# A change to a kernel

A Trainium2 kernel in Tile. Each change is traced through the code before it is run; then its result is given, and at the end why.

## The inputs

From the reference program:

~~~python
D_MODEL = 1024
BATCH = 1
SEQ = 2048
DEPTH = 1
CHUNK = 64
D_MIX = D_MODEL
HEAD_DIM = 64
ATT_WIDTH = 3 * D_MIX // 8
ATT_HEADS = ATT_WIDTH // HEAD_DIM
ATT_PAST_CHUNKS = 8
ATT_BAND = (ATT_PAST_CHUNKS + 1) * CHUNK
REL_CLIP = 128
ML_WIDTH = 3 * D_MIX // 8
ML_HEADS = ML_WIDTH // HEAD_DIM
CONV_WIDTH = 4
GLA_WIDTH = D_MIX - ATT_WIDTH - ML_WIDTH
GLA_HEADS = 4
GLA_DV = GLA_WIDTH // GLA_HEADS
GLA_DK = GLA_DV // 2
GLA_KW = GLA_HEADS * GLA_DK
GLA_RANK = 16
GLA_TAU = 16.0
IN_SPLITS = (ATT_WIDTH, ATT_WIDTH, ATT_WIDTH, ATT_WIDTH,
             ML_WIDTH, ML_WIDTH, ML_WIDTH, ML_WIDTH, ML_HEADS, ML_HEADS, ML_WIDTH,
             GLA_KW, GLA_KW, GLA_WIDTH, GLA_RANK, GLA_WIDTH)
D_IN = sum(IN_SPLITS)
EPS = 1e-6
NEG = -1e30
kernel_name = "hymba_chunk_attn_mlstm_gla_trunk"
_drawn_inputs = setup_inputs
def setup_inputs(seed: int = 0) -> dict:
    key = jax.random.key(seed)
    ks = jax.random.split(key, 12)
    f32 = jnp.float32
    x = jax.random.normal(ks[0], (BATCH, SEQ, D_MODEL), f32)
    norm_g = 1.0 + 0.1 * jax.random.normal(ks[1], (DEPTH, D_MODEL), f32)
    w_in = jax.random.normal(ks[2], (DEPTH, D_MODEL, D_IN), f32) * D_MODEL ** -0.5
    f_bias = jnp.broadcast_to(jnp.linspace(3.0, 6.0, ML_HEADS, dtype=f32), (DEPTH, ML_HEADS))
    i_bias = 0.1 * jax.random.normal(ks[3], (DEPTH, ML_HEADS), f32)
    b_gates = jnp.concatenate([i_bias, f_bias + 0.1 * jax.random.normal(ks[4], (DEPTH, ML_HEADS), f32)], axis=-1)
    conv_w = jax.random.normal(ks[5], (DEPTH, CONV_WIDTH, 2 * ML_WIDTH), f32) * CONV_WIDTH ** -0.5
    w_alpha = jax.random.normal(ks[6], (DEPTH, GLA_RANK, GLA_KW), f32) * GLA_RANK ** -0.5
    b_alpha = 0.1 * jax.random.normal(ks[7], (DEPTH, GLA_KW), f32)
    rel_bias = 0.1 * jax.random.normal(ks[8], (DEPTH, ATT_HEADS, 2 * REL_CLIP + 1), f32)
    ml_norm_g = 1.0 + 0.1 * jax.random.normal(ks[9], (DEPTH, ML_WIDTH), f32)
    gla_norm_g = 1.0 + 0.1 * jax.random.normal(ks[10], (DEPTH, GLA_WIDTH), f32)
    k_out, k_fin = jax.random.split(ks[11])
    w_out = jax.random.normal(k_out, (DEPTH, D_MIX, D_MODEL), f32) * D_MIX ** -0.5
    final_g = 1.0 + 0.1 * jax.random.normal(k_fin, (D_MODEL,), f32)
    return {"x": x, "norm_g": norm_g, "w_in": w_in, "b_gates": b_gates, "conv_w": conv_w,
            "w_alpha": w_alpha, "b_alpha": b_alpha, "rel_bias": rel_bias, "ml_norm_g": ml_norm_g,
            "gla_norm_g": gla_norm_g, "w_out": w_out, "final_g": final_g}
def setup_inputs(seed=0):
    import zlib
    import numpy as np
    out = dict(_drawn_inputs(seed))
    spreads = {}
    factors = {'b_alpha': 4.268, 'rel_bias': 22.3, 'ml_norm_g': 3.071}
    for name, (base, spread) in spreads.items():
        noise = np.random.default_rng([zlib.crc32(name.encode()), seed]).standard_normal(out[name].shape)
        drawn = base * np.exp(spread * noise) if base else spread * noise
        out[name] = __import__('jax').numpy.asarray(drawn.astype(out[name].dtype))
    for name, factor in factors.items():
        out[name] = (out[name] * factor).astype(out[name].dtype)
    return out
~~~

## The kernel

This version passes the check below. Parts that the changes do not touch are left out, as marked.

~~~python
from contextlib import ExitStack
import concourse.bass as bass
import concourse.tile as tile
from concourse import mybir
from concourse.masks import make_identity
from concourse._compat import with_exitstack
FP32 = mybir.dt.float32
FR = mybir.dt.float32r
AF = mybir.ActivationFunctionType
ALU = mybir.AluOpType
AX = mybir.AxisListType
PSUM = bass.MemoryType.PSUM
DRAM = bass.MemoryType.DRAM
P = 128
D = 1024
KT = D // P
QT = 512
ST = 256
L = 128
NC = QT // L
AH, MH, GH = 6, 6, 4
EPS = 1e-6
NEG = -1e30
AHEAD = 1500
G0 = 96
class Flow:
    def __init__(self):
        self.t = 0.0
        self.chains = {}
        self.idle = []
    def start(self, name, gen):
        assert name not in self.chains, name
        self.chains[name] = [gen, self.t]
    def step(self, name):
        c = self.chains[name]
        try:
            pe, gap = next(c[0])
        except StopIteration:
            del self.chains[name]
            return
        self.t += pe
        c[1] = self.t + gap
    def piece(self, us):
        self.t += us
        for n in list(self.chains):
            if n in self.chains and self.chains[n][1] <= self.t:
                self.step(n)
    def need(self, name):
        while name in self.chains:
            n = min(self.chains, key=lambda m: self.chains[m][1])
            if self.chains[n][1] > self.t:
                self.idle.append((name, n, self.chains[n][1] - self.t))
                self.t = self.chains[n][1]
            self.step(n)
    finish = need
def run_all(gen):
    for _ in gen:
        pass
def merge(a, b, na, nb):
    acc = 0
    live = True
    while a is not None or b is not None:
        if a is not None and (b is None or acc <= 0):
            acc += nb
            try:
                next(a)
                yield
            except StopIteration:
                a = None
        elif b is not None:
            acc -= na
            try:
                next(b)
                yield
            except StopIteration:
                b = None
def spread(a, na, b, nb):
    run_all(merge(a, b, na, nb))
def f32(ap):
    return ap.bitcast(FP32)
@with_exitstack
def trunk_kernel(ctx: ExitStack, tc: tile.TileContext, xT, x, w_f, w_t, w_o, w_gates, norm_g, conv_w,
                 gate_sel, one_row, bias, ml_g, gla_g, final_g, out):
    nc = tc.nc
    S = x.shape[0]
    NQ = S // QT
    dram = ctx.enter_context(tc.tile_pool(name="dram", bufs=1, space=DRAM))
    const = ctx.enter_context(tc.tile_pool(name="const", bufs=1))
    q_d = dram.tile([AH // 2, 2, P, S], FP32, name="q_d")
    k_d = dram.tile([AH, 2, 64, S], FP32, name="k_d")
    v_d = dram.tile([AH, S, P], FP32, name="v_d")
    ga_d = dram.tile([P, 3, S], FP32, name="ga_d")
    y_d = dram.tile([NQ, P, KT, QT], FP32, name="y_d")
    ident = const.tile([P, P], FP32, name="ident")
    make_identity(nc, ident)
    ones = const.tile([P, P], FP32, name="ones")
    nc.vector.memset(ones, 1.0)
    mhalf = const.tile([P, 16], FP32, name="mhalf")
    nc.vector.memset(mhalf, -0.5)
    turn = {"n": 0}
    def other():
        turn["n"] += 1
        return nc.gpsimd if turn["n"] % 3 == 0 else nc.vector
    ctx.enter_context(tc.manual_schedule(engines={mybir.EngineType.PE}))
    flow = Flow()
    psum_i = ctx.enter_context(tc.tile_pool(name="psum_i", bufs=2, space=PSUM))
    pg_ = ctx.enter_context(ExitStack())
    wring = pg_.enter_context(tc.tile_pool(name="wring", bufs=5))
    wraws = pg_.enter_context(tc.tile_pool(name="wraws", bufs=2))
    xs = pg_.enter_context(tc.tile_pool(name="xs", bufs=KT))
    ev = pg_.enter_context(tc.tile_pool(name="ev", bufs=2))
    with ExitStack() as pa_:
        psum = pa_.enter_context(tc.tile_pool(name="psum", bufs=1, space=PSUM))
        xraws = pa_.enter_context(tc.tile_pool(name="xraws", bufs=4, side="right"))
        gpool = pa_.enter_context(tc.tile_pool(name="gpool", bufs=5, side="right"))
        big = pa_.enter_context(tc.tile_pool(name="big", bufs=2, side="right"))
        one = pa_.enter_context(tc.tile_pool(name="one", bufs=1, side="right"))
        def bank(tag, n=1):
            return (psum_i if tag == "ip" else psum).tile([P, 512], FP32, name=tag, bufs=n)
        warm = bank("pw")
        for _ in range(14):
            nc.tensor.matmul(warm[:, 0:P], ones, ones, start=True, stop=True)
        def d_tile():
            return big.tile([P, 6, L], FP32, name="dd", bufs=1)
        ng = one.tile([P, KT], FP32, name="ng")
        cw = one.tile([P, 6, 4], FP32, name="cw")
        wg = one.tile([P, KT, 32], FP32, name="wg")
        nc.gpsimd.memset(wg, 0.0)
        onerow = one.tile([P, 1], FP32, name="onerow")
        gsel = one.tile([P, 2 * P], FP32, name="gsel")
        zero6 = one.tile([P, 1], FP32, name="zero6")[G0:G0 + MH]
        nc.vector.memset(zero6, 0.0)
        mlg = one.tile([P, 3], FP32, name="mlg")
        rows = one.tile([P, QT], FP32, name="rows")
        nc.gpsimd.memset(rows, 0.0)
        Cbd = one.tile([P, 3, 130], FP32, name="Cbd")
        nc.gpsimd.memset(Cbd, 0.0)
        sel = one.tile([P, 6, P], FR, name="sel")
        hl_nm = one.tile([P, QT], FR, name="hl_nm")
        hl_iw = one.tile([P, NC], FR, name="hl_iw")
# ... lines 141 to 150 left out
        cap = one.tile([P, L], FP32, name="cap")
        nc.gpsimd.memset(cap, 0.0)
        nc.gpsimd.affine_select(out=cap, in_=cap, pattern=[[1, L]], compare_op=ALU.is_ge, fill=NEG, base=0, channel_multiplier=-1)
        rst16 = one.tile([P, ST], FP32, name="rst16")
        nc.vector.memset(rst16, 1.0)
        nc.vector.memset(rst16.rearrange("p (b i) -> p b i", i=16)[:, :, 0:1], 0.0)
        hsel = one.tile([P, 4], FP32, name="hsel")
        hs4 = one.tile([P, 4, 32], FP32, name="hs4")
        nc.vector.memset(hs4, 0.0)
        msk = one.tile([P, 8, 16], FP32, name="msk")
# ... lines 161 to 170 left out
        glg = one.tile([P, 2], FP32, name="glg")
        Kt = one.tile([P, 7, P], FP32, name="Kt")
        nc.gpsimd.memset(Kt, 0.0)
        Qb = one.tile([P, 8, 4, 16], FP32, name="Qb")
        nc.gpsimd.memset(Qb, 0.0)
        NP = 4
        prd = one.tile([P, NP, ST], FP32, name="prd")
        nc.gpsimd.memset(prd, 0.0)
        st = {"zb": None, "m": zero6, "S": None, "B": None}
        def g_tile(shape):
            return gpool.tile(shape, FP32, name="g")
        def load_consts():
            nc.sync.dma_start(wg[:, :, 0:28], w_gates)
            nc.sync.dma_start(onerow, one_row)
            nc.sync.dma_start(gsel, gate_sel)
            nc.sync.dma_start(cw, conv_w)
            nc.sync.dma_start(mlg, ml_g)
            nc.vector.tensor_scalar(mlg, mlg, 0.25, None, op0=ALU.mult)
            nc.sync.dma_start(glg, gla_g)
            nc.vector.tensor_scalar(glg, glg, 0.5, None, op0=ALU.mult)
        def load_w(src, k):
            w = wring.tile([P, 2 * D], FR, name="w").rearrange("p (k l n) -> p k l n", k=k, l=2)
            with tc.high_priority(offset=AHEAD):
                raw = wraws.tile([P, D], FP32, name="wraw")
                nc.sync.dma_start(raw, src)
                rv = raw.rearrange("p (k n) -> p k n", k=k)
                nc.scalar.copy(w[:, :, 0, :], rv)
                other().tensor_tensor(w[:, :, 1, :], rv, f32(w[:, :, 0, :]), op=ALU.subtract)
            return w
        def proj_g(name, X, out_, per):
            w = load_w(w_f[_F.index(name)], KT)
            ps = bank("ip", 2)
            for k in range(KT):
                nc.tensor.matmul(ps, w[:, k, 0, :], X[k][:, 0, :], start=(k == 0), stop=False)
                nc.tensor.matmul(ps, w[:, k, 0, :], X[k][:, 1, :], start=False, stop=False)
                nc.tensor.matmul(ps, w[:, k, 1, :], X[k][:, 0, :], start=False, stop=(k == KT - 1))
                if k % per == per - 1:
                    yield
            out_.append(ps)
        def proj_f(name, X):
            out_ = []
            for _ in proj_g(name, X, out_, 4):
                flow.piece(12 * 0.227)
            return out_[0]
        def proj_t(j, X, evac):
            ws = [load_w(w_t[j, g], 2) for g in range(4)]
            for tt in range(NC):
                t = slice(tt * P, (tt + 1) * P)
                ps = bank("ip", 2)
                for k in range(KT):
                    w = ws[k // 2][:, k % 2]
                    nc.tensor.matmul(ps, X[k][:, 0, t], w[:, 0, :], start=(k == 0), stop=False)
                    nc.tensor.matmul(ps, X[k][:, 0, t], w[:, 1, :], start=False, stop=False)
                    nc.tensor.matmul(ps, X[k][:, 1, t], w[:, 0, :], start=False, stop=(k == KT - 1))
                    if k % 4 == 3:
                        flow.piece(12 * 0.227)
                with tc.high_priority(offset=AHEAD):
                    evac(tt, ps)
        def log_sigmoid(pairs):
            for dst, src, ab in pairs:
                nc.scalar.activation(ab, src, AF.Abs)
                nc.vector.tensor_scalar(dst, src, 0.0, None, op0=ALU.min)
                nc.scalar.activation(ab, ab, AF.Exp, scale=-1.0)
            for dst, src, ab in pairs:
                nc.scalar.activation(ab, ab, AF.Ln, bias=1.0)
                nc.vector.tensor_tensor(dst, dst, ab, op=ALU.subtract)
        def prep_x(q):
            t0 = q * QT
            rs = big.tile([P, NC], FP32, name="rs")
            for tt in range(NC):
                xt = xraws.tile([P, D], FP32, name="xraw")
# ... lines 242 to 244 left out
            nc.gpsimd.tensor_tensor(rs, rs, mhalf[:, 0:NC], op=ALU.pow)
            dg = g_tile([P, NC, P])
            for tt in range(NC):
                nc.vector.tensor_scalar(dg[:, tt, :], ident, rs[:, tt:tt + 1], None, op0=ALU.mult)
            return dg
        def prep(q, R, dg):
            t0 = q * QT
            while "gla_in" in flow.chains:
                yield 0.0, 1.0
            rb = bank("pw")
            nc.tensor.matmul(rb, ones, dg.rearrange("p a t -> p (a t)"), start=True, stop=True)
            rbs = g_tile([P, QT])
            nc.scalar.copy(rbs, rb)
            raws = []
            for g in range(4):
                raw = xraws.tile([P, 2, QT], FP32, name="xraw")
# ... lines 261 to 265 left out
            yield 0.9, 8.0
            gp = bank("pw")
            for g in range(4):
                for j in range(2):
# ... lines 270 to 272 left out
                if g % 2 == 1:
                    yield 2.0, 2.0
            g1 = g_tile([P, QT])
            nc.scalar.activation(g1, gp, AF.Identity, bias=onerow)
            R["raws"], R["g1"] = raws, g1
        def split_x(raws):
            X = []
            with tc.high_priority(offset=AHEAD):
                for g in range(4):
                    for j in range(2):
                        xk = xs.tile([P, 2, QT], FR, name="x")
                        nc.scalar.copy(xk[:, 0, :], raws[g][:, j, :])
                        other().tensor_tensor(xk[:, 1, :], raws[g][:, j, :], f32(xk[:, 0, :]), op=ALU.subtract)
                        X.append(xk)
            return X
        def gates(q, g1, R):
            t0 = q * QT
            pb = bank("pw")
            nc.tensor.matmul(pb, gsel[:, P:2 * P], g1, start=True, stop=True)
            gi = g_tile([P, QT])[G0:G0 + MH]
            fm = g_tile([P, QT])[G0:G0 + MH]
            nc.vector.tensor_copy(gi, pb[32:32 + MH])
            nc.scalar.copy(fm, pb[0:MH])
            yield 0.9, 3.0
            pa = bank("pw")
            nc.tensor.matmul(pa, gsel[:, 0:P], g1, start=True, stop=True)
            ls = big.tile([P, QT], FP32, name="ls", bufs=1)
            log_sigmoid([(ls, pa, g_tile([P, QT])), (fm, fm, g_tile([P, QT])[G0:G0 + MH])])
            R["ls"] = ls
            mr = g_tile([P, QT])[G0:G0 + MH]
            nc.vector.tensor_tensor_scan(mr, fm, gi, st["m"], op0=ALU.add, op1=ALU.max)
            bc = g_tile([P, QT])[G0:G0 + MH]
            for c in range(NC):
                cs = slice(c * L, (c + 1) * L)
                nc.vector.tensor_tensor_scan(bc[:, cs], ones[G0:G0 + MH], fm[:, cs], 0.0, op0=ALU.mult, op1=ALU.add)
            c4 = lambda t: t.rearrange("p (c t) -> p c t", t=L)
            nm = bc
            gb_ = gi
# ... lines 311 to 318 left out
            iw = rows[G0:G0 + MH]
            nc.vector.tensor_tensor(iw[:, 0:L], nm[:, 0:L], st["m"].broadcast_to([MH, L]), op=ALU.add)
            nc.vector.tensor_tensor(c4(iw)[:, 1:NC], c4(nm)[:, 1:NC], c4(mr)[:, 0:NC - 1, L - 1:L].broadcast_to([MH, NC - 1, L]),
                                    op=ALU.add)
            nc.scalar.activation(iw, iw, AF.Exp)
            ml = big.tile([P, 1], FP32, name="ml")[G0:G0 + MH]
            nc.vector.tensor_copy(ml, mr[:, QT - 1:QT])
            st["m"] = ml
            il = iw.rearrange("p (c t) -> p c t", t=L)[:, :, L - 1]
            nc.scalar.copy(hl_iw[G0:G0 + MH], il)
            nc.vector.tensor_tensor(hl_iw[32:32 + MH], il, f32(hl_iw[G0:G0 + MH]), op=ALU.subtract)
            yield 0.9, 22.0
            rt_ps = bank("pw")
            for c in range(NC):
                nc.tensor.transpose(out=rt_ps[:, c * P:(c + 1) * P], in_=rows[:, c * L:(c + 1) * L], identity=ident)
            rt = big.tile([P, NC, 4, 2, 3], FP32, name="rt")
# ... lines 335 to 338 left out
            yield 0.5, 3.0
            il_ps = bank("pw")
            for h in range(MH):
                nc.tensor.matmul(il_ps[:, NC * h:NC * h + NC], sel[:, h, :], hl_iw, start=True, stop=True)
            iwl = big.tile([P, MH, NC], FP32, name="iwl")
# ... lines 344 to 346 left out
        def sig_tile(ps):
            th = ev.tile([P, QT], FP32, name="e")
            with tc.high_priority(offset=AHEAD):
                nc.scalar.activation(th, ps, AF.Tanh, scale=0.5)
            return th
        def silu_tile(ps):
            th = sig_tile(ps)
            with tc.high_priority(offset=AHEAD):
                nc.vector.scalar_tensor_tensor(th, th, 1.0, ps, op0=ALU.add, op1=ALU.mult)
            return th
        def proj_v(X):
            vg = big.tile([P, NC, 256], FP32, name="vg", bufs=1)
            vs = []
            def evac1(tt, ps):
                v = ev.tile([P, AH, 2, 64], FR, name="hl")
                v5 = v.rearrange("p (a b) l d -> p a b l d", b=2)
                pv4 = ps[:, 0:384].rearrange("p (a b d) -> p a b d", b=2, d=64)
                nc.scalar.copy(vg[:, tt, P:2 * P], ps[:, 384:512])
                for b in range(2):
                    nc.scalar.copy(v5[:, :, b, b, :], pv4[:, :, b, :])
                    nc.vector.tensor_tensor(v5[:, :, b, 1 - b, :], pv4[:, :, b, :], f32(v5[:, :, b, b, :]), op=ALU.subtract)
                t0 = st["q"] * QT + tt * P
                nc.sync.dma_start(v_d[:, t0:t0 + P, :].rearrange("h t d -> t h d"), f32(v).rearrange("p h l d -> p h (l d)"))
            def evac0(tt, ps):
                v = big.tile([P, 6, 65], FP32, name="v", bufs=NC)
                vs.append(v)
                nc.scalar.activation(v[:, :, 0:64], ps[:, 0:384].rearrange("p (h d) -> p h d", h=6), AF.Copy, scale=1.0 / 32)
                nc.gpsimd.memset(v[:, :, 64:65], 1.0 / 32)
                nc.scalar.copy(vg[:, tt, 0:P], ps[:, 384:512])
            proj_t(0, X, evac0)
            yield vs, vg
            proj_t(1, X, evac1)
            yield
        def proj_z(X):
            z = big.tile([P, 2, QT], FP32, name="zg", bufs=1)
            pq = proj_f("gq", X)
            with tc.high_priority(offset=AHEAD):
                nc.scalar.activation(z[:, 0, :], pq, AF.Copy, scale=32.0 ** -0.5)
            pk = proj_f("gk", X)
            with tc.high_priority(offset=AHEAD):
                nc.scalar.copy(z[:, 1, :], pk)
            return z
        def proj_gg(X):
            gg = big.tile([P, 2, QT], FP32, name="gg", bufs=1)
            for b in range(2):
                ps = proj_f(f"gg{b}", X)
                th = silu_tile(ps)
                nc.gpsimd.tensor_scalar(gg[:, b, :], th, glg[:, b:b + 1], None, op0=ALU.mult)
            return gg
        def proj_m(X):
            qk = big.tile([P, 6, QT], FP32, name="qk", bufs=1)
            tail = big.tile([P, 6, 3], FP32, name="tail")
            for b in range(6):
                ps = proj_f(("mq" if b < 3 else "mk") + str(b % 3), X)
                zb = big.tile([P, 3 + QT], FP32, name="u", bufs=1)
                with tc.high_priority(offset=AHEAD):
                    nc.scalar.copy(zb[:, 3:], ps)
                if st["zb"] is None:
                    nc.gpsimd.memset(zb[:, 0:3], 0.0)
                else:
                    nc.gpsimd.tensor_copy(zb[:, 0:3], st["zb"][:, b, :])
                nc.gpsimd.tensor_copy(tail[:, b, :], zb[:, QT:QT + 3])
                acc = qk[:, b, :]
                nc.scalar.activation(acc, zb[:, 0:QT], AF.Copy, scale=cw[:, b, 0:1])
                for i in range(1, 4):
                    nc.vector.scalar_tensor_tensor(acc, zb[:, i:i + QT], cw[:, b, i:i + 1], acc, op0=ALU.mult, op1=ALU.add)
                th = ev.tile([P, QT], FP32, name="e")
                nc.scalar.activation(th, acc, AF.Tanh, scale=0.5)
                nc.vector.scalar_tensor_tensor(acc, th, 1.0, acc, op0=ALU.add, op1=ALU.mult)
            st["zb"] = tail
            return qk
        def proj_gm(X):
            gm = big.tile([P, 3, QT], FP32, name="gm", bufs=1)
            for a in range(3):
                th = sig_tile(proj_f(f"mo{a}", X))
                nc.gpsimd.tensor_scalar(th, th, 1.0, mlg[:, a:a + 1], op0=ALU.add, op1=ALU.mult)
                sl = silu_tile(proj_f(f"mg{a}", X))
                nc.gpsimd.tensor_tensor(gm[:, a, :], th, sl, op=ALU.mult)
            return gm
        def att_in(q, X, b, ps):
# ... lines 427 to 431 left out
            hl = ev.tile([P, 2, QT], FR, name="hl")
            scl = 0.125 if b < 3 else 1.0
            with tc.high_priority(offset=AHEAD):
                nc.scalar.activation(hl[:, 0, :], ps, AF.Copy, scale=scl)
                nc.vector.scalar_tensor_tensor(hl[:, 1, :], ps, scl, f32(hl[:, 0, :]), op0=ALU.mult, op1=ALU.subtract)
            if b < 3:
                nc.sync.dma_start(q_d[b, :, :, t0:t0 + QT].rearrange("l d t -> d l t"), f32(hl))
            else:
                for h in range(2):
                    nc.sync.dma_start(k_d[2 * (b - 3) + h, :, :, t0:t0 + QT].rearrange("l d t -> d l t"),
                                      f32(hl[64 * h:64 * h + 64]))
        A_TILES = [f"a{c}{i}" for c in "qkg" for i in range(3)]
        kept = []
        def proj_a(q, X):
            for b, name in enumerate(A_TILES):
                if q == NQ - 1 and (kept or not flow.chains):
                    kept.append((b, name))
                    continue
                att_in(q, X, b, proj_f(name, X))
        def proj_kept(X):
            for b, name in kept:
                out_ = []
                yield from proj_g(name, X, out_, 1)
                att_in(NQ - 1, X, b, out_[0])
        def m_tile(shape):
            return big.tile(shape, FP32, name="m", bufs=3)
        def mlstm_out(q, hf, cs, R):
            while "gm" not in R:
                yield 0.0, 1.0
            gm = R["gm"]
            ht_ps = bank("mt")
            for p in range(3):
                nc.tensor.transpose(out=ht_ps[:, p * P:(p + 1) * P], in_=hf[:, p * P:(p + 1) * P], identity=ident)
            hbt = m_tile([P, 3, P])
            nc.vector.tensor_tensor(hbt, ht_ps[:, 0:384].rearrange("p (a t) -> p a t", a=3), gm[:, :, cs], op=ALU.mult)
            nc.sync.dma_start(y_d[q, :, 3:6, cs], hbt)
            yield 0.35, 1.0
        def held_out(q, held, R):
            for c in range(NC - 1):
                while len(held) <= c:
                    yield 0.0, 1.0
                while flow.t < held[c][2]:
                    yield 0.0, held[c][2] - flow.t
                yield from mlstm_out(q, *held[c][0:2], R)
        def mlstm(q, qk, vs, R, held=None):
            rt, iwl = R["rt"], R["iwl"]
            for c in range(NC):
# ... lines 479 to 482 left out
                C = Cbd
                dd = d_tile()
                dps = [bank("s", 2) for _ in range(2)]
                for h in range(6):
                    nc.tensor.matmul(dps[h % 2][:, (h // 2) * L:(h // 2 + 1) * L], sel[:, h, :], hl_nm[:, cs], start=True, stop=True)
# ... lines 488 to 491 left out
                nc.scalar.activation(dd, dd, AF.Exp)
                yield 0.7, 7.0 if c == 0 else 4.5
                sps = [bank("s", 2) for _ in range(2)]
                for h in range(6):
                    r = slice(64 * (h % 2), 64 * (h % 2) + 64)
                    nc.tensor.matmul(sps[h % 2][:, (h // 2) * L:(h // 2 + 1) * L], qk[r, 3 + h // 2, cs], qk[r, h // 2, cs],
                                     start=True, stop=True)
                kt_ps = bank("mt")
                for p in range(3):
                    nc.tensor.transpose(out=kt_ps[:, p * P:(p + 1) * P], in_=qk[:, 3 + p, cs], identity=ident)
                kw = m_tile([P, 6, 64])
                for b in range(2):
                    nc.vector.tensor_tensor(kw[:, 3 * b:3 * b + 3, :],
# ... lines 505 to 511 left out
                if not first:
                    ox = bank("s", 2)
                    for a in range(3):
                        nc.tensor.matmul(ox[:, 130 * a:130 * a + 130], qk[:, a, cs], C[:, a, :], start=True, stop=True)
                o_ps = bank("s", 2)
                ov = o_ps[:, :390].rearrange("p (a b d) -> p b a d", a=3, b=2)
                for a in range(3):
                    for b in range(2):
                        nc.tensor.matmul(ov[:, b, a, :], dd[:, 3 * b + a, :], v[:, 2 * a + b, :], start=True, stop=True)
                if not first:
                    oc = m_tile([P, 2, 3, 65])
                    nc.vector.tensor_tensor(oc, ox[:, :390].rearrange("p (a b d) -> p b a d", a=3, b=2),
                                            rt[:, c, 3, :].rearrange("p (b a) -> p b a", b=2).unsqueeze(3).broadcast_to([P, 2, 3, 65]),
# ... lines 525 to 527 left out
                if t0 + L < S:
                    c_ps = bank("mt")
                    cv = c_ps[:, :195].rearrange("p (a d) -> p a d", a=3)
                    for h in range(6):
                        nc.tensor.matmul(cv[64 * (h % 2):64 * (h % 2) + 64, h // 2, :], kw[:, 3 * (h % 2) + h // 2, :], v[:, h, :],
                                         start=True, stop=True)
                    for b in range(2):
                        r = slice(64 * b, 64 * b + 64)
                        for a in range(3):
                            dst = C[r, a, 65 * b:65 * b + 65]
                            if first:
                                nc.vector.tensor_copy(dst, cv[r, a, :])
                            else:
                                nc.vector.scalar_tensor_tensor(dst, dst, iwl[r, 2 * a + b, c:c + 1], cv[r, a, :],
                                                               op0=ALU.mult, op1=ALU.add)
                sq = m_tile([P, 2, 3, 64])
                nc.scalar.activation(sq, ov[:, :, :, 0:64], AF.Square)
                sm = big.tile([P, 4, 2, 3], FP32, name="sm")
                nc.vector.tensor_reduce(out=sm[:, 0], in_=sq, axis=AX.X, op=ALU.add)
                nc.vector.tensor_scalar(sm[:, 1], ov[:, :, :, 64], -1.0, None, op0=ALU.mult)
                nc.vector.tensor_tensor(sm[:, 1], sm[:, 1], rt[:, c, 2, :].rearrange("p (b a) -> p b a", b=2), op=ALU.max)
                nc.vector.tensor_tensor(sm[:, 1], ov[:, :, :, 64], sm[:, 1], op=ALU.max)
                nc.vector.reciprocal(sm[:, 1], sm[:, 1])
                nc.gpsimd.tensor_tensor(sm[:, 2], sm[:, 1], sm[:, 1], op=ALU.mult)
                nc.gpsimd.tensor_tensor(sm[:, 2], sm[:, 2], sm[:, 0], op=ALU.mult)
                nc.gpsimd.tensor_scalar(sm[:, 2], sm[:, 2], 1.0 / 64, EPS, op0=ALU.mult, op1=ALU.add)
                nc.gpsimd.tensor_tensor(sm[:, 2], sm[:, 2], mhalf[:, 0:6].rearrange("p (b a) -> p b a", b=2), op=ALU.pow)
                nc.gpsimd.tensor_tensor(sm[:, 3], sm[:, 2], sm[:, 1], op=ALU.mult)
                late_ = held is not None and c < NC - 1
                hb = g_tile([P, QT])[:, 0:384].rearrange("p (a b d) -> p a b d", a=3, b=2) if late_ else m_tile([P, 3, 2, 64])
                nc.vector.tensor_tensor(hb.rearrange("p a b d -> p b a d"), ov[:, :, :, 0:64],
                                        sm[:, 3].unsqueeze(3).broadcast_to([P, 2, 3, 64]), op=ALU.mult)
                hf = hb.rearrange("p a b d -> p (a b d)")
                if late_:
                    held.append((hf, cs, flow.t + 9.0))
                    yield 1.7, 3.0
                    continue
                yield 1.7, 9.0 if c < NC - 1 or q == NQ - 1 else 17.0
                yield from mlstm_out(q, hf, cs, R)
        def n_tile(shape, name="n"):
            return big.tile(shape, FP32, name=name, bufs=1 if name == "dr" else 2)
        b16 = lambda t: t.rearrange("p (b i) -> p b i", i=16)
        def gla_in(q, z, R, G):
            NB = ST // 16
            while "iwl" not in R:
                yield 0.0, 1.0
            prd2 = None
            if q == NQ - 1:
                prd2 = xraws.tile([P, D], FP32, name="xraw").rearrange("p (e t) -> p e t", t=ST)
            ls_all = R["ls"]
            for sub in range(2):
                ts_ = slice(sub * ST, (sub + 1) * ST)
                qq, k, ls = z[:, 0, ts_], z[:, 1, ts_], ls_all[:, ts_]
                al = one.tile([P, ST], FP32, name="al")
                nc.scalar.activation(al, ls, AF.Exp, scale=1.0 / 16)
                gk = one.tile([P, ST], FP32, name="gk")
                nc.gpsimd.tensor_copy(gk, k)
                lc = big.tile([P, ST], FP32, name="lc")
                nc.vector.tensor_tensor_scan(lc, rst16, ls, 0.0, op0=ALU.mult, op1=ALU.add)
                qt = big.tile([P, ST], FP32, name="qt")
                nc.scalar.activation(qt, lc, AF.Exp, scale=1.0 / 16)
                dl = big.tile([P, 2, 8], FP32, name="dl")
                nc.vector.tensor_copy(dl, qt.rearrange("p (c b i) -> p c b i", c=2, i=16)[:, :, :, 15])
                nc.vector.tensor_tensor(b16(lc), b16(lc)[:, :, 15:16].broadcast_to([P, NB, 16]), b16(lc), op=ALU.subtract)
                nc.scalar.activation(lc, lc, AF.Exp, scale=1.0 / 16)
                nc.vector.tensor_tensor(lc, lc, k, op=ALU.mult)
                nc.vector.tensor_tensor(qt, qq, qt, op=ALU.mult)
                Dt = big.tile([P, 2, 9, 9], FP32, name="Dt")
                nc.gpsimd.memset(Dt, 1.0)
                for i in range(1, 9):
                    nc.vector.tensor_tensor(Dt[:, :, i, 0:i], Dt[:, :, i - 1, 0:i],
                                            dl[:, :, i - 1:i].broadcast_to([P, 2, i]), op=ALU.mult)
                dr_ps = bank("pw")
                prds = [prd, prd2 or prd]
                yield 0.0, 4.0
                for c in range(16):
                    if c:
                        nc.gpsimd.tensor_tensor(b16(gk)[:, :, 0:c], b16(gk)[:, :, 0:c],
                                                b16(al)[:, :, c:c + 1].broadcast_to([P, NB, c]), op=ALU.mult)
                    pc = b16(prds[c // NP % 2][:, c % NP, :])
                    nc.gpsimd.tensor_tensor(pc[:, :, 0:c + 1], b16(gk)[:, :, 0:c + 1],
                                            b16(qq)[:, :, c:c + 1].broadcast_to([P, NB, c + 1]), op=ALU.mult)
                    if c % NP == NP - 1:
                        yield 0.0, 6.0
                        for e in range(c - NP + 1, c + 1):
                            w = 16 if e < 4 else e + 1
                            nc.tensor.matmul(b16(dr_ps[32 * (e % 4):32 * (e % 4) + 32, 0:ST])[:, :, 0:w], hs4[:, e // 4, :],
                                             b16(prds[e // NP % 2][:, e % NP, :])[:, :, 0:w], start=(e < 4), stop=(e >= 12), skip_group_check=True)
                        yield 0.35, 0.0
                dr = n_tile([P, ST], "dr")
                nc.scalar.copy(dr, dr_ps[:, 0:ST])
                G[sub] = (lc, qt, Dt, dr)
        def gla_out(q, yc, gg, ts):
            y_ps = bank("gb")
            for b in range(2):
                nc.tensor.transpose(out=y_ps[:, b * P:(b + 1) * P], in_=yc[:, b * P:(b + 1) * P], identity=ident)
            yt = n_tile([P, 2, P])
            nc.vector.tensor_tensor(yt, y_ps[:, 0:256].rearrange("p (b t) -> p b t", b=2), gg[:, :, ts], op=ALU.mult)
            nc.sync.dma_start(y_d[q, :, 6:8, ts], yt)
            yield 0.25, 0.5
        def held_gla(q, gg, held):
            for c in range(NC):
                while len(held) <= c:
                    yield 0.0, 1.0
                while flow.t < held[c][2]:
                    yield 0.0, held[c][2] - flow.t
                yield from gla_out(q, held[c][0], gg(), held[c][1])
        def gla(q, vg, gg, G, held=None):
            for sub in range(2):
                t0 = q * QT + sub * ST
                while sub not in G:
                    yield 0.0, 1.0
# ... lines 640 to 643 left out
                for c in range(2):
                    cs = slice(c * L, (c + 1) * L)
                    q0 = one.tile([P, 8, 16], FP32, name="q0")
                    nc.vector.tensor_tensor(q0, q4[:, c], Dt[:, c, 0:8, 0:1].broadcast_to([P, 8, 16]), op=ALU.mult)
                    kd = one.tile([P, 8, 16], FP32, name="kd")
                    nc.vector.tensor_tensor(kd, ko[:, c], Dt[:, c, 8, 1:9].unsqueeze(2).broadcast_to([P, 8, 16]), op=ALU.mult)
                    v = vg[:, 2 * sub + c, :]
                    for h in range(4):
                        r = slice(32 * h, 32 * h + 32)
                        nc.scalar.copy(Qb[r][:, :, h, :], b16(qt)[r, 8 * c:8 * c + 8, :])
                    for i in range(1, 8):
                        nc.gpsimd.tensor_tensor(Kt[:, i - 1, 0:16 * i].rearrange("p (b j) -> p b j", j=16), ko[:, c, 0:i, :],
                                                Dt[:, c, i, 1:1 + i].unsqueeze(2).broadcast_to([P, i, 16]), op=ALU.mult)
                    tb = bank("gb")
                    nc.tensor.transpose(out=tb[:, 0:P], in_=dr[:, cs], identity=ident)
                    nc.tensor.transpose(out=tb[:, P:2 * P], in_=kd.rearrange("p b i -> p (b i)"), identity=ident)
                    of_ps = bank("ga")
                    for i in range(1, 8):
                        nc.tensor.matmul(of_ps[:, 64 * i:64 * i + 64], Kt[:, i - 1, :], Qb[:, i, :, :].rearrange("p h i -> p (h i)"),
                                         start=True, stop=True)
                    kdt = big.tile([P, P], FP32, name="kdt", bufs=1)
                    nc.scalar.copy(kdt, tb[:, P:2 * P])
                    at = one.tile([P, 4, 8, 16], FP32, name="at")
# ... lines 667 to 671 left out
                    nc.vector.tensor_tensor(at[:, :, 1:, :], of_ps.rearrange("p (b h i) -> p h b i", h=4, i=16)[:, :, 1:, :],
                                            at[:, :, 1:, :], op=ALU.add)
                    yield 1.2, 6.0 if held is None else 4.5
                    o_ps = bank("ga")
                    Sp = st["S"]
                    Sb = st["B"]
                    if Sb is not None:
                        nc.tensor.matmul(o_ps[:, 0:256], q0.rearrange("p b i -> p (b i)"), Sb.rearrange("p h d -> p (h d)"), start=True, stop=False)
                    for h in range(4):
                        nc.tensor.matmul(o_ps[:, 64 * h:64 * h + 64], at[:, h].rearrange("p b i -> p (b i)"),
                                         v[:, 64 * h:64 * h + 64], start=(Sb is None), stop=(Sb is None or h == 3))
                    if t0 + cs.stop < S:
                        s_ps = tb[:, 2 * P:2 * P + 64]
# ... lines 685 to 687 left out
                        Sn = big.tile([P, 64], FP32, name="Sst")
                        if Sp is None:
                            nc.vector.tensor_copy(Sn, s_ps)
                        else:
                            nc.vector.scalar_tensor_tensor(Sn, Sp, Dt[:, c, 8, 0:1], s_ps, op0=ALU.mult, op1=ALU.add)
                        Sbn = big.tile([P, 4, 64], FP32, name="Sbd")
                        nc.vector.tensor_tensor(Sbn, Sn.unsqueeze(1).broadcast_to([P, 4, 64]), hsel.unsqueeze(2).broadcast_to([P, 4, 64]),
                                                op=ALU.mult)
                        st["S"], st["B"] = Sn, Sbn
                    o4 = o_ps[:, :256].rearrange("p (h d) -> p h d", h=4)
                    ts = slice(sub * ST + c * L, sub * ST + (c + 1) * L)
                    if held is not None:
                        if not held:
                            ocs = xraws.tile([P, D], FP32, name="xraw").rearrange("p (c h d) -> p c h d", c=NC, h=4)
# ... lines 702 to 706 left out
                    sm = big.tile([P, 4], FP32, name="sm4")
                    nc.vector.tensor_reduce(out=sm, in_=sq, axis=AX.X, op=ALU.add)
                    nc.vector.tensor_scalar(sm, sm, 1.0 / 64, EPS, op0=ALU.mult, op1=ALU.add)
                    nc.gpsimd.tensor_tensor(sm, sm, mhalf[:, 0:4], op=ALU.pow)
                    yv = sq if held is None else o4
                    nc.vector.tensor_tensor(yv, o4, sm.unsqueeze(2).broadcast_to([P, 4, 64]), op=ALU.mult)
                    yc = yv.rearrange("p h d -> p (h d)")
                    if held is not None:
                        held.append((yc, ts, flow.t + 8.0))
                        yield 1.0, 1.0
                        continue
                    yield 1.0, 9.0
                    yield from gla_out(q, yc, gg, ts)
        nc.sync.dma_start(ng, norm_g)
        R = {}
        flow.start("prep", prep(0, R, prep_x(0)))
        load_consts()
        flow.finish("prep")
        X = split_x(R["raws"])
        flow.start("gates", gates(0, R["g1"], R))
        for q in range(NQ):
            st["q"] = q
            flow.need("gla_in")
            flow.need("gla")
            if q == NQ - 1:
                z = proj_z(X)
                G, gh, mh = {}, [], []
                tail = proj_v(X)
                vs, vg = next(tail)
                flow.start("gla_in", gla_in(q, z, R, G))
                gg = proj_gg(X)
                next(tail)
                flow.start("gla", gla(q, vg, gg, G, gh))
                flow.start("gla_out", held_gla(q, lambda: gg, gh))
                flow.need("mlstm")
                qk = proj_m(X)
                flow.need("gates")
                st["per"] = 2
                M = dict(R)
                flow.start("mlstm", mlstm(q, qk, vs, M, mh))
                flow.start("mlstm_out", held_out(q, mh, M))
                M["gm"] = proj_gm(X)
                proj_a(q, X)
                break
            z = proj_z(X)
            G = {}
            tail = proj_v(X)
            vs, vg = next(tail)
            gg = proj_gg(X)
            flow.start("gla_in", gla_in(q, z, R, G))
            next(tail)
            flow.start("gla", gla(q, vg, gg, G))
            flow.need("mlstm")
            dg = prep_x(q + 1)
            qk = proj_m(X)
            flow.need("gates")
            M = dict(R)
            flow.start("mlstm", mlstm(q, qk, vs, M))
            M["gm"] = proj_gm(X)
            R = {}
# ... lines 767 to 769 left out
            X = split_x(R["raws"])
            flow.start("gates", gates(q + 1, R["g1"], R))
        for name in ("gla", "gla_out", "mlstm", "mlstm_out"):
            flow.need(name)
    with ExitStack() as pb_:
        psum = pb_.enter_context(tc.tile_pool(name="psumb", bufs=2, space=PSUM, reuse_waits="tile"))
        early = pb_.enter_context(tc.tile_pool(name="early", bufs=2, side="right", reuse_waits="tile"))
        big = pb_.enter_context(tc.tile_pool(name="bbig", bufs=2, side="right", reuse_waits="tile"))
        one = early
        NB = {"s": 2, "tp": 3, "w": 1, "ip": 2}
        def pbank(tag):
            return (psum_i if tag == "ip" else psum).tile([P, 512], FP32, name=tag, bufs=NB[tag])
        bt = one.tile([P, AH, 256], FP32, name="bt", bufs=1)
        nc.sync.dma_start(bt, bias[:, :, 0:256])
        bc = one.tile([P, AH], FP32, name="bc", bufs=1)
# ... lines 785 to 788 left out
        mz = one.tile([P, 384], mybir.dt.bfloat16, name="mz", bufs=1)
        nc.gpsimd.memset(mz, 0.0)
        nc.gpsimd.memset(mz[64:128, 0:64], NEG)
        latep = ctx.enter_context(tc.tile_pool(name="late", bufs=1, reuse_waits="tile"))
        wo = {}
        fgs = []
        ys = [big.tile([P, 2, QT], FR, name="y", bufs=6) for _ in range(6)]
        ys.append(latep.tile([P, 2, QT], FR, name="y"))
        def load_wo(Y):
            lag = []
            def put(w, raw, eng):
                lag.append((w, raw, eng))
                if len(lag) > 2:
                    split_late(*lag.pop(0))
            for n, k in enumerate((3, 4, 5, 6, 7, 0, 1, 2)):
                raw = wraws.tile([P, D], FP32, name="wraw")
                nc.sync.dma_start(raw, w_o[k])
                if n < 5:
                    w = wring.tile([P, 2 * D], FR, name="w").rearrange("p (l n) -> p l n", l=2)
                    wo[k, 0], wo[k, 1] = w[:, :, 0:512], w[:, :, 512:1024]
                    put(w, raw, other())
                else:
                    for j in range(2):
                        w = wo[k, j] = xs.tile([P, 2, 512], FR, name="x")
                        put(w, raw[:, 512 * j:512 * j + 512], other())
                yield
                if n % 2 == 0 and n < 5:
                    ks = (3 + n, 4 + n)[:2 if n < 4 else 1]
                    raw = wraws.tile([P, D], FP32, name="wraw").rearrange("p (k t) -> p k t", t=QT)[:, 0:len(ks)]
                    nc.sync.dma_start(raw, y_d[0, :, ks[0]:ks[-1] + 1, :])
# ... lines 819 to 824 left out
            for j in range(2):
                fg = ev.tile([P, QT], FP32, name="e")
                nc.sync.dma_start(fg, final_g[512 * j:512 * j + 512].partition_broadcast(P))
                fgs.append(fg)
        def split_late(w, raw, eng):
            tc.keep_in_program_order(nc.scalar.copy(w[:, 0, :], raw))
            tc.keep_in_program_order(eng.tensor_tensor(w[:, 1, :], raw, f32(w[:, 0, :]), op=ALU.subtract))
        cur = {}
        def scores(q, h, out_):
# ... lines 834 to 836 left out
            qq = early.tile([P, 2, QT], FR, name="qq")
# ... lines 838 to 841 left out
            kk = early.tile([P, 1024], FR, name="kk")
            dma.dma_start(f32(kk[:, :nk]), k_d[h, :, :, kb:kb + nk].rearrange("l d t -> (l d) t"))
            vv = big.tile([P, 8, P], FR, name="vv", bufs=3)
            dma.dma_start(f32(vv[:, :nk // P, :]), v_d[h, kb:kb + nk, :].rearrange("(b p) d -> p b d", p=P))
            pts, pair = [], []
            for tt in range(NC):
# ... lines 848 to 851 left out
                nA = max(0, n - 256)
                segs = ([(0, nA)] if nA else []) + [(nA, n - nA)]
                sps = [pbank("s") for _ in segs]
                for sp, (c0, cn) in zip(sps, segs):
                    for l in range(2):
                        nc.tensor.matmul(sp[:, :cn], qq[:, l, tt * P:(tt + 1) * P], kk[:, ko + c0:ko + c0 + cn],
                                         start=(l == 0), stop=(l == 1))
                    if sp is not sps[-1]:
                        yield
                if q == 0:
                    if tt < 2:
                        pair.append(big.tile([P, 640], FP32, name="pt", bufs=8))
                    pt = pair[(0, 1, 1, 0)[tt]]
                    pt = pt[:, (512, 384, 0, 0)[tt]:][:, 0:n]
                else:
                    pt = big.tile([P, 640], FP32, name="pt", bufs=8)
                sm = big.tile([P, 4], FP32, name="sm", bufs=8)
                init = -NEG
                for a, (sp, (c0, cn)) in enumerate(zip(sps, segs)):
                    last = a == len(segs) - 1
                    in1 = bt[:, h, 256 - cn:256] if last else mz[:, 384 - cn:384]
                    nc.vector.tensor_tensor_reduce(out=pt[:, c0:c0 + cn], in0=sp[:, :cn], in1=in1, scale=-1.0, scalar=init,
                                                   op0=ALU.add, op1=ALU.min, accum_out=sm[:, a:a + 1])
# ... lines 875 to 879 left out
                yield
            out_.append((vv, pts, nk // P))
        def y_tile(q, k):
            if len(ys) == 7 and (k == 7 or k < 3 and q == 1):
                ys.extend(ev.tile([P, 2, QT], FR, name="hl") for _ in range(2))
            if len(ys) == 9 and k < 3 and q == 1:
                ys.extend(xs.tile([P, 2, QT], FR, name="x") for _ in range(2))
            if k >= 3:
                return ys[(0, 1, 2, 6, 7)[k - 3]]
            return ys[3 + k if q % 2 == 0 else 8 + k]
        def split_y(src, q, k):
            yk = y_tile(q, k)
            nc.scalar.copy(yk[:, 0, :], src)
            nc.gpsimd.tensor_tensor(yk[:, 1, :], src, f32(yk[:, 0, :]), op=ALU.subtract)
            return yk
        def mix(q, h, Y, vv, pts, nkb):
            mr = slice(64 * (h % 2), 64 * (h % 2) + 64)
            cr = slice(64 - 64 * (h % 2), 128 - 64 * (h % 2))
            if h % 2 == 0:
                cur["cc"] = big.tile([P, QT], FP32, name="cc")
                cur["gt"] = big.tile([P, QT], FP32, name="gt")
# ... lines 901 to 903 left out
            for pr in range(NC // 2):
                pp = pts[2 * pr:2 * pr + 2]
                one_use, two_use = [], []
                for b in range(nkb):
                    use = tuple(tt for tt in range(2) if pp[tt][1] <= b < pp[tt][1] + pp[tt][2])
                    if use:
                        (one_use if len(use) == 1 else two_use).append((b, use))
                packs, width = [], 1024
                for b, use in one_use + two_use:
# ... lines 913 to 919 left out
            def turn_(pr, pp, g, pk, last):
# ... lines 921 to 927 left out
                ph = big.tile([P, 512], FR, name="ph", bufs=3)
                pl = big.tile([P, 512], FR, name="pl", bufs=3)
# ... lines 930 to 960 left out
        def two(a, b):
            yield from a
            yield from b
        def attention0(Y, nxt):
            done = []
            for h in range(AH):
                b = mix(0, h - 2, Y, *done[h - 2]) if h >= 2 else None
                yield from merge(scores(0, h, done), b, 6, 6)
            yield from merge(scores(1, 0, nxt), two(mix(0, AH - 2, Y, *done[AH - 2]), mix(0, AH - 1, Y, *done[AH - 1])), 8, 12)
        def attention(q, Y, done):
            for h in range(len(done), AH + 1):
                a = scores(q, h, done) if h < AH else None
                b = mix(q, h - 1, Y, *done[h - 1]) if h else None
                yield from merge(a, b, 8, 14)
        def out_mm(q, Y):
            for tt in range(NC):
                t = slice(tt * P, (tt + 1) * P)
                ts_ = slice(q * QT + tt * P, q * QT + (tt + 1) * P)
                xr = latep.tile([P, D], FP32, name="xr", bufs=2)
                nc.sync.dma_start(xr, x[ts_, :])
                sm = big.tile([P, 4], FP32, name="sm4")
                for j in range(2):
# ... lines 983 to 991 left out
                    jk = latep.tile([P, 512], FP32, name="jk")
# ... lines 993 to 1004 left out
        def load_y(q, Y, k):
            raw = wraws.tile([P, D], FP32, name="wraw")[:, 0:QT]
            nc.sync.dma_start(raw, y_d[q, :, k, :])
            Y[k] = split_y(raw, q, k)
        YN = 4 * 2 * KT
        YA = {}
        nxt = []
        first = attention0(YA, nxt)
        for _ in proj_kept(X):
            next(first, None)
        wl = load_wo(YA)
        for _ in first:
            next(wl, None)
        run_all(wl)
        for q in range(1, NQ):
            YB = {}
# ... lines 1021 to 1023 left out
            YA = YB
# ... lines 1025 to 1027 left out
_SPLIT = [384] * 8 + [6, 6, 384, 128, 128, 256, 16, 256]
_NAMES = ["aq", "ak", "av", "ag", "mq", "mk", "mv", "mo", "mi", "mf", "mg", "gq", "gk", "gv", "ga", "gg"]
_F = ([f"mq{i}" for i in range(3)] + [f"mk{i}" for i in range(3)] + ["gq", "gk"] + [f"aq{i}" for i in range(3)]
      + [f"ak{i}" for i in range(3)] + [f"ag{i}" for i in range(3)] + [f"mo{i}" for i in range(3)]
      + [f"mg{i}" for i in range(3)] + [f"gg{i}" for i in range(2)])
def _layout(inputs):
# ... lines 1034 to 1036 left out
    S = x.shape[0]
# ... lines 1038 to 1042 left out
    def blk_f(m):
        return m.reshape(KT, P, P).transpose(1, 0, 2).reshape(P, KT * P)
    def blk_t(m):
        return m.reshape(4, 2, P, 512).transpose(0, 2, 1, 3).reshape(4, P, 2 * 512)
    cat = lambda *n: np.concatenate([col[i] for i in n], 1)
    def etile(n):
        if n in ("gq", "gk"):
            return col[n]
        i = int(n[2])
        return col[n[:2]][:, i * P:(i + 1) * P]
# ... lines 1053 to 1082 left out
def _build(nc, arrays, S):
    h = {n: nc.dram_tensor(f"in_{n}", v.shape, mybir.dt.from_np(v.dtype), kind="ExternalInput").ap() for n, v in arrays.items()}
    out = nc.dram_tensor("out_0", (S, D), FP32, kind="ExternalOutput").ap()
    with tile.TileContext(nc, schedule_with_timeline_sim=True) as tc:
        trunk_kernel(tc, h["xT"], h["x"], h["w_f"], h["w_t"], h["w_o"], h["w_gates"], h["norm_g"], h["conv_w"],
                     h["gate_sel"], h["one_row"], h["bias"], h["ml_g"], h["gla_g"], h["final_g"], out)
def kernel(**inputs):
    import concourse.bacc as _bacc
    from concourse.bass_utils import run_bass_kernel_spmd as _run
    arrays = _layout(inputs)
    S = arrays["x"].shape[0]
    nc = _bacc.Bacc("TRN2", target_bir_lowering=False, num_devices=1)
    _build(nc, arrays, S)
    r = _run(nc, [{f"in_{n}": v for n, v in arrays.items()}], core_ids=[0])
    return r.results[0]["out_0"].reshape(1, S, D)
~~~

## The check

Each version is built for the chip and then run in the instruction-level simulator with its race detector on. The run must end, and the outputs must be finite and agree with the reference within bounds. A version can fail by a data race, a semaphore race, a deadlock, NaN or inf, wrong values, a read of memory that it has not written, or a refusal by the build. The simulator fills memory that was never written with NaN and refuses most reads of bytes that still belong to an earlier tile. Tile gives a tile its slot at its first write; tiles of one tag take their slots in the order in which the code first writes them, while other ready work may be reordered; a deadlock over slots is found when the kernel is built.

## Change 1, to the kernel above

~~~diff
--- before.py
+++ after.py
@@ -209,8 +209,9 @@
             out_.append(ps)
         def proj_f(name, X):
             out_ = []
-            for _ in proj_g(name, X, out_, 4):
-                flow.piece(12 * 0.227)
+            per = st.get("per", 4)
+            for _ in proj_g(name, X, out_, per):
+                flow.piece(3 * per * 0.227)
             return out_[0]
         def proj_t(j, X, evac):
             ws = [load_w(w_t[j, g], 2) for g in range(4)]
@@ -734,10 +735,6 @@
                 tail = proj_v(X)
                 vs, vg = next(tail)
                 flow.start("gla_in", gla_in(q, z, R, G))
-                gg = proj_gg(X)
-                next(tail)
-                flow.start("gla", gla(q, vg, gg, G, gh))
-                flow.start("gla_out", held_gla(q, lambda: gg, gh))
                 flow.need("mlstm")
                 qk = proj_m(X)
                 flow.need("gates")
@@ -745,6 +742,10 @@
                 M = dict(R)
                 flow.start("mlstm", mlstm(q, qk, vs, M, mh))
                 flow.start("mlstm_out", held_out(q, mh, M))
+                gg = proj_gg(X)
+                next(tail)
+                flow.start("gla", gla(q, vg, gg, G, gh))
+                flow.start("gla_out", held_gla(q, lambda: gg, gh))
                 M["gm"] = proj_gm(X)
                 proj_a(q, X)
                 break
~~~

### Trace

1. Hunks in order.
   - `proj_f`: `per = st.get("per", 4)` and `flow.piece(3 * per * 0.227)`. This touches the interleaving on PE and the `ip` banks.
   - The first block hunk, in the last round, removes `proj_gg`, `next(tail)` and the starts of `gla` and `gla_out` from before `proj_m`.
   - The second puts them after the starts of `mlstm` and `mlstm_out`, before `proj_gm`. Tags touched include `gg`, `e`, `hl`, `w`, `vg`, `dr`, `xraw`, `g`, `m`, PSUM `ip`, `gb`, `ga`.

2. `per`. `st["per"] = 2` is set after `flow.need("gates")` in the last round, so `proj_m` still uses 4. With 2, `if k % per == per - 1` yields at k=1,3,5,7. The k=7 yield comes after `stop=(k == KT - 1)`, and `out_.append(ps)` runs when the generator ends. The pieces are 4 × 1.362, the same total as 2 × 2.724. Chains never allocate `ip`, so a piece in mid-group leaves the open group's bank alone.

3. Names. `gla(q, vg, gg, G, gh)` follows `gg = proj_gg(X)`, and the lambda is called only after `held` fills. `vg[:, tt, P:2 * P]` is written by `evac1` in `next(tail)`, ahead of `gla`. `evac1` also writes `v_d`, before the attention phase reads it. `st["q"]` is still NQ-1. These close.

4. Does a poll spin for ever? `mlstm_out` yields until `"gm" in R`. `need` would loop if called before `M["gm"]`; no `need` stands between the start of `mlstm` and that assignment. `piece` steps each chain at most once.

5. Longer lives. The held `hb` tiles are three `g` tiles of five, and the gates that use `g` finished at `need("gates")`. The last `hb` takes one `m` slot of three; each `hbt` frees its own after its DMA. `gg` has one buffer, whose earlier reader ended at `flow.need("gla")`. `prd2` and `ocs` take two of four `xraw` slots.

6. `dr` has one buffer. `gla_in` may reach its second `nc.scalar.copy(dr, dr_ps[:, 0:ST])` before `gla` has transposed the first. The copy waits for those PE transposes. Does PE wait on the copy first? Only a new `pw` bank would, and no chain of the last round takes `pw` after this one. PE goes on and the copy gets its slot.

7. `gb` has one bank, and PE keeps program order. `tb = bank("gb")` is written before `yield 1.2, 6.0 if held is None else 4.5`, and used again after it as `s_ps = tb[:, 2 * P:2 * P + 64]`. `gla_out` takes `bank("gb")` for `y_ps`. If `gla_out` steps in that gap, its transpose waits for a slot that a later PE matmul must free: a deadlock. Does that happen?
   - With the append at T, `gla_out` is due at T+8. `gla` is due at T+2.
   - With 1.362 pieces and no other chain's cost, `gla` steps at 2.362, leaves t=3.562 and is due at 8.062. Piece ends come at 4.92, 6.29, 7.65 and 9.01. At 9.01 both are due, and `gla` was started first, so it steps first.
   - One 0.35 from `gla_in` gives 7.998, still below 8.
   - A `mlstm` step of 0.7 or 1.7 after `tb` moves the third piece past 8.062 too, which is safe. Such a step between T and the `tb` step, with no other chain's cost after it, gives 8.35 against a due time of 8.76: `gla_out` would go first.

8. Which chunks matter? The last has `if t0 + cs.stop < S` false, so `tb` is not used after its yield. Chunks 1 and 2 have the exposure. By printed costs `gla` starts about 33 us of projection after `mlstm`, so `mlstm`'s last steps can overlap those windows. Part of `mlstm`'s body is left out, so the exact phase cannot be fixed. In chunk 1 only a step in the short interval before `tb` can do harm.

9. `proj_a` keeps tiles once `flow.chains` is empty. The change moves the time at which the chains end, so a different number may be kept. `proj_kept` accepts an empty list, and `load_wo` still follows it, so X and `hl` keep their order.

10. Weighing. Data order, names and slot lives close. The riskiest access is `y_ps` in the single `gb` bank, closed in the plain case of chunk 1 by the 4.5 gap against `flow.t + 8.0` and by `gla` standing before `gla_out` in the chain order. A deadlock at build stays possible through a badly timed `mlstm` step, but no printed line makes it certain. The forecast is a narrow pass.

Verdict before the run: it passes the check (chance of passing: 60 in 100).

### Result

The version deadlocked.

~~~text
DeadlockException: Deadlock detected!
Tile q0_7709 (needed by I-7710, InstTensorTensor from kernel.py::648) is waiting for a slot of tag 'q0' (without tag= or offset=, a tile's tag is its name) of pool 'one' (bufs=1); all of that tag's slots are held by q0_7568.
Tile kd_7835 (needed by I-7836, InstTensorTensor from kernel.py::650) is waiting for a slot of tag 'kd' (without tag= or offset=, a tile's tag is its name) of pool 'one' (bufs=1); all of that tag's slots are held by kd_7711.
Tile w_8064 (needed by I-8067, InstTensorCopy from kernel.py::197) is waiting for a slot of tag 'w' (without tag= or offset=, a tile's tag is its name) of pool 'wring' (bufs=5); all of that tag's slots are held by w_7616, w_7746, w_7871, w_7924, w_7958.
Tile gb_7646 (needed by I-7647, InstMatmult from kernel.py::624) is waiting for a slot of tag 'gb' (without tag= or offset=, a tile's tag is its name) of pool 'psum' (bufs=1); all of that tag's slots are held by gb_7583.
Tile wraw_8275 (needed by I-8276, InstDMACopy from kernel.py::195) is waiting for a slot of tag 'wraw' (without tag= or offset=, a tile's tag is its name) of pool 'wraws' (bufs=2); all of that tag's slots are held by wraw_8065, wraw_8173.
If the tiles on a line above must be live at the same time, raise bufs= for their tag or give some of them another tag.
  line 1096, in kernel: _build(nc, arrays, S)
  line 1087, in _build: with tile.TileContext(nc, schedule_with_timeline_sim=True) as tc:
~~~

## Trying a fix

Step 7 found this: `gb_7646` (line 624, `y_ps`) needs the slot of `gb_7583`, the open `tb`; PE order also strands `q0_7568`, holding up `q0_7709`. A repair can keep `gla_out` out until `s_ps` is written; PSUM's eight banks allow no second `gb`.

~~~diff
--- before.py
+++ after.py
@@ -177,5 +177,5 @@
         prd = one.tile([P, NP, ST], FP32, name="prd")
         nc.gpsimd.memset(prd, 0.0)
-        st = {"zb": None, "m": zero6, "S": None, "B": None}
+        st = {"zb": None, "m": zero6, "S": None, "B": None, "tb": False}
         def g_tile(shape):
             return gpool.tile(shape, FP32, name="g")
@@ -631,6 +631,6 @@
                 while len(held) <= c:
                     yield 0.0, 1.0
-                while flow.t < held[c][2]:
-                    yield 0.0, held[c][2] - flow.t
+                while st["tb"] or flow.t < held[c][2]:
+                    yield 0.0, max(0.5, held[c][2] - flow.t)
                 yield from gla_out(q, held[c][0], gg(), held[c][1])
         def gla(q, vg, gg, G, held=None):
@@ -673,5 +673,7 @@
                     nc.vector.tensor_tensor(at[:, :, 1:, :], of_ps.rearrange("p (b h i) -> p h b i", h=4, i=16)[:, :, 1:, :],
                                             at[:, :, 1:, :], op=ALU.add)
+                    st["tb"] = True
                     yield 1.2, 6.0 if held is None else 4.5
+                    st["tb"] = False
                     o_ps = bank("ga")
                     Sp = st["S"]
~~~

`gla` runs from its resumption to the next yield without another chain, so `st["tb"]` covers exactly the gap in which `tb` is open. `gla_out` can then take `gb` only before `tb` or after the last `s_ps` access. The 0.5 minimum keeps `need` advancing to `gla` instead of polling an overdue chain for ever. No memory is added. The remaining risk is a second slot fault in the new order that this deadlock hid; printed slot lives show none. Chance of passing: 85 in 100.

The patched version passed the check.

The run confirms that holding `gla_out` back while `st["tb"]` is set removes the deadlock, and that no second slot fault follows; the patched version was not run on a chip. The patch cures the fault and keeps every line of change 1. It gives up the placing of `gla_out` inside the `tb` gap, and its 0.5 minimum can make that chain due slightly after its held time. The flag covers slightly more than the gap that the try calls exact: it is also set in the last chunk, where no `s_ps` write follows, and there the wait is not needed.

## Why change 1 failed

The deciding rule comes from `manual_schedule` and the slot wait together: a PE instruction that waits for a slot must not stand ahead of the PE matmul that the slot's holder still needs. The yield of `gla` between `tb` and `s_ps` allows that order. Before the change `gla` started before `proj_m` and before the last round's `mlstm`; only timing kept `gla_out` out of the gap.

On a chip. The build stops while the instructions are being ordered, so no program exists and nothing reaches a chip.

The trace in hindsight. Steps 7 and 8 found the true cycle and even a case that loses with no other chain's cost after it (8.35 against 8.76). Step 10 then forecast a pass because "no printed line makes it certain", resting on "`gla` standing before `gla_out` in the chain order", an order that helps only when both are due.

What was not carried through is that `mlstm` now stands before `gla` in `flow.chains`. After the append at T, a piece can end at T+2.362. An `mlstm` step of 1.7 in the same `piece` loop puts the `tb` step at 4.062, so `gla` leaves at 5.262 and is due at 9.762. Pieces then end at 6.624, 7.986 and 9.348, where `gla_out` is due and `gla` is not. So the `mlstm` cost of 1.7 loses in that interval. The 33 us of step 8 is the projection time between the two starts; the printed part of `mlstm` does not fix how long the chains overlap after it. The messages show that `gla_out` fell into the gap, but not which chain step moved the times in this build, so the `mlstm` step is a possible path and not a proven one.

The patched version no longer depends on this arithmetic, since `gla_out` tests `st["tb"]` as well as the time.

To carry over. When a change moves the start of generator chains whose PE order is fixed, or the lengths of the pieces that step them, find every tile that a PE instruction must still write or read after a yield and whose tag another chain can take while no slot is free. If only a time margin keeps that chain out, add the PE costs of all chains now live, in chain order, and treat one losing case as a likely deadlock.
